# A change to a kernel

A Trainium2 kernel in Tile. Each change is traced through the code before it is run; then its result is given, and at the end why.

## The inputs

From the reference program:

~~~python
D_MODEL = 2048
BATCH = 1
SEQ = 256
DEPTH = 2
CHUNK = 64
MIX_A = D_MODEL
MIX_B = D_MODEL
MIX = MIX_A + MIX_B
H_A = 8
DV_A = MIX_A // H_A
DK_A = DV_A // 2
QK_A = H_A * DK_A
H_B = 8
DB = MIX_B // H_B
CONV_W = 4
LRU_C = 8.0
EPS = 1e-6
SEG_SIZES = [2 * QK_A, MIX_A, MIX_A, MIX_A, H_A, H_A, MIX_B, MIX_B]
SPLIT_AT = [int(s) for s in np.cumsum(SEG_SIZES)[:-1]]
N_IN = int(sum(SEG_SIZES))
kernel_name = "hymba_style_mlstm_rglru_trunk"
_drawn_inputs = setup_inputs
def setup_inputs(seed: int = 0) -> dict:
    key = jax.random.key(seed)
    ks = jax.random.split(key, 20)
    f32 = jnp.float32
    n = lambda k, shp: jax.random.normal(k, shp, f32)
    u_lam = jax.random.uniform(ks[13], (DEPTH, MIX_B), f32, 0.9, 0.999)
    s_lam = u_lam ** (1.0 / LRU_C)
    return {
        "x": n(ks[0], (BATCH, SEQ, D_MODEL)),
        "norm_g": 1.0 + 0.02 * n(ks[1], (DEPTH, D_MODEL)),
        "w_in": n(ks[2], (DEPTH, D_MODEL, N_IN)) * (D_MODEL ** -0.5),
        "i_bias": 0.1 * n(ks[3], (DEPTH, H_A)),
        "f_bias": jnp.linspace(3.0, 6.0, H_A, dtype=f32)[None, :] + 0.1 * n(ks[4], (DEPTH, H_A)),
        "qk_conv": n(ks[5], (DEPTH, CONV_W, 2 * QK_A)) * (CONV_W ** -0.5),
        "head_norm_g": 1.0 + 0.02 * n(ks[6], (DEPTH, MIX_A)),
        "lru_conv_w": n(ks[7], (DEPTH, CONV_W, MIX_B)) * (CONV_W ** -0.5),
        "lru_conv_b": 0.02 * n(ks[8], (DEPTH, MIX_B)),
        "w_a": n(ks[9], (DEPTH, H_B, DB, DB)) * (DB ** -0.5),
        "b_a": 0.02 * n(ks[10], (DEPTH, MIX_B)),
        "w_x": n(ks[11], (DEPTH, H_B, DB, DB)) * (DB ** -0.5),
        "b_x": 0.02 * n(ks[12], (DEPTH, MIX_B)),
        "lam": jnp.log(s_lam) - jnp.log1p(-s_lam),
        "w_out": n(ks[14], (DEPTH, MIX, D_MODEL)) * (MIX ** -0.5),
        "final_g": 1.0 + 0.02 * n(ks[15], (D_MODEL,)),
    }
def setup_inputs(seed=0):
    import zlib
    import numpy as np
    out = dict(_drawn_inputs(seed))
    spreads = {}
    factors = {'i_bias': 27.637, 'head_norm_g': 4.782, 'b_a': 64.0, 'b_x': 39.946, 'final_g': 7.561}
    for name, (base, spread) in spreads.items():
        noise = np.random.default_rng([zlib.crc32(name.encode()), seed]).standard_normal(out[name].shape)
        drawn = base * np.exp(spread * noise) if base else spread * noise
        out[name] = __import__('jax').numpy.asarray(drawn.astype(out[name].dtype))
    for name, factor in factors.items():
        out[name] = (out[name] * factor).astype(out[name].dtype)
    return out
~~~

## The kernel

This version passes the check below. Parts that the changes do not touch are left out, as marked.

~~~python
from collections import deque
from contextlib import ExitStack
import concourse.bass as bass
import concourse.tile as tile
from concourse import mybir
from concourse.masks import make_identity
from concourse._compat import with_exitstack
F32 = mybir.dt.float32
F32R = mybir.dt.float32r
AF = mybir.ActivationFunctionType
ALU = mybir.AluOpType
AX = mybir.AxisListType
PSUM = bass.MemoryType.PSUM
P = 128
D = 2048
T = 256
KT = D // P
DEPTH = 2
NH = 8
NG = 4
EPS = 1e-6
DK_SCALE = 128.0 ** -0.5
C_QK, C_V, C_O, C_Z, C_XB, C_ZB = 0, 2048, 4096, 6144, 8208, 10256
O_NG, O_HG, O_QKW, O_LW, O_LB, O_BA, O_BX, O_LAM, NPAR = 0, 16, 32, 96, 160, 176, 192, 208, 224
AHEAD = 3
LANDING = 4
BORDER = 7
def _nunits(item):
    return {"in": 4, "out": 2, "gate": 1, "last": 8}[item[0]]
def _sequence():
    def units(item):
        return [(item, j) for j in range(_nunits(item))]
    seq = []
    for l in range(DEPTH):
        for g in range(NG):
            fill = [("out", l, g - 1, c) for c in range(4)] if g > 0 else []
# ... lines 37 to 44 left out
            seq += us
        if l + 1 < DEPTH:
            u = [u for c in range(4) for u in units(("out", l, NG - 1, c))]
            seq += [u[i] for i in (0, 2, 1, 3, 4, 5, 6, 7)]
# ... lines 49 to 51 left out
def _plan():
    return list(dict.fromkeys(item for item, _ in _sequence()))
def _blocks():
    at, n = {}, 0
    for item in _plan():
        for j in range(_nunits(item)):
            at[item, j] = n
            n += 1
    return at
def _by_channel(l, kind, g):
    return (kind, g) == ("zb", NG - 1)
@with_exitstack
def tile_trunk(ctx, tc, x, xt, par, gw, gb, ws, final_g, out):
    nc = tc.nc
    V, S, G, PE = nc.vector, nc.scalar, nc.gpsimd, nc.tensor
    const = ctx.enter_context(tc.tile_pool(name="const", bufs=1))
    wraw = ctx.enter_context(tc.tile_pool(name="wraw", bufs=3))
    wsp = ctx.enter_context(tc.tile_pool(name="wsp", bufs=4))
    act = ctx.enter_context(tc.tile_pool(name="act", bufs=1))
    work = ctx.enter_context(tc.tile_pool(name="work", bufs=1))
    small = ctx.enter_context(tc.tile_pool(name="small", bufs=2))
    dram = ctx.enter_context(tc.tile_pool(name="dram", bufs=1, space=bass.MemoryType.DRAM))
    psum = ctx.enter_context(tc.tile_pool(name="psum", bufs=1, space=PSUM))
    st = {"nload": 0, "credit": 0.0, "nprep": 0, "pair": 0, "aux": 0}
    def aux(name):
        st["aux"] = 1 - st["aux"]
        return psum.tile([P, 512], F32, tag=f"aux{st['aux']}", name=name, bufs=2)
    def new_acc():
        st["pair"] = 1 - st["pair"]
        return psum.tile([P, 2, 512], F32, tag=f"acc{st['pair']}", name="acc")
    warm = const.tile([P, 1], F32, name="warm")
    V.memset(warm, 0.0)
    S.copy(out=warm, in_=warm)
    xd = [dram.tile([P, 2, 512], F32, name=f"x_d{c}") for c in range(4)]
    def new_x_acc():
        st["xa"] = act.tile([P, 2, D], F32, tag="xacc", name="x_acc")
    def load_x_acc():
        new_x_acc()
        for c in range(4):
            nc.sync.dma_start(out=st["xa"][:, :, 512 * c : 512 * c + 512], in_=xd[c])
    def store_x(c):
        S.dma_start(out=xd[c], in_=st["xa"][:, :, 512 * c : 512 * c + 512])
# ... lines 94 to 97 left out
    pars = const.tile([P, DEPTH, NPAR], F32, name="pars")
    S.dma_start(out=pars[:, 0, 0:16], in_=par[:, 0:16])
    S.dma_start(out=pars[:, 0, 16:NPAR], in_=par[:, 16:NPAR])
    S.dma_start(out=pars[:, 1, :], in_=par[:, NPAR : 2 * NPAR])
    XTAGS = ("sA", "sC", "sD", "sE")
    def load_xt(c, b):
        if b == 0:
            xT_parts.append(work.tile([P, 4, T], F32, tag=XTAGS[c], name=f"xp{c}"))
        k = 4 * c + 2 * b
        nc.sync.dma_start(out=xT_parts[c][:, 2 * b : 2 * b + 2, :], in_=xtv[:, k : k + 2, :])
    def load_x(c):
        if c == 0:
            nc.sync.dma_start(out=gbs, in_=gb.rearrange("h (l c) -> h l c", l=DEPTH))
            for l in range(DEPTH):
                nc.sync.dma_start(out=gwr[l], in_=gw[l])
            new_ss()
        cs = slice(512 * c, 512 * c + 512)
        nc.sync.dma_start(out=st["xa"][:, :, cs], in_=xv[:, :, cs])
    def use_x(c):
        square_sum(c)
        store_x(c)
        if c == 3:
            st["x_in"] = True
    gbs = const.tile([NH, DEPTH, 2], F32, name="gbs")
    gwr = [small.tile([P, KT, 16], F32, tag="gwr", name=f"gwr{l}") for l in range(DEPTH)]
    ident = const.tile([P, P], F32, name="ident")
    make_identity(nc, ident)
    ones = const.tile([P, P], F32, name="ones")
    G.memset(ones, 1.0)
    epst = const.tile([P, 1], F32, name="epst")
    G.memset(epst, EPS)
    def tt_(o, a, b, op):
        return V.tensor_tensor(out=o, in0=a, in1=b, op=op)
    def stt(o, a, s, b, op0, op1):
        return V.scalar_tensor_tensor(out=o, in0=a, scalar=s, in1=b, op0=op0, op1=op1)
    def ts_(o, a, s1, op0, s2=None, op1=None):
        if s2 is None:
            return V.tensor_scalar(out=o, in0=a, scalar1=s1, scalar2=None, op0=op0)
        return V.tensor_scalar(out=o, in0=a, scalar1=s1, scalar2=s2, op0=op0, op1=op1)
    def log1p_exp_half(x_, tl):
        z = tl("z")
        stt(z, x_, -1.0, x_, ALU.mult, ALU.min)
        S.activation(out=z, in_=z, func=AF.Exp)
        d = tl("d")
        ts_(d, z, 2.0, ALU.add)
        V.reciprocal(out=d, in_=d)
        s = tl("s")
# ... lines 145 to 147 left out
        p = d
        ts_(p, s2, 1.0 / 15, ALU.mult)
        for c in (13, 11, 9, 7, 5, 3):
            stt(p, p, 1.0 / c, s2, ALU.add, ALU.mult)
        stt(p, p, 1.0, s, ALU.add, ALU.mult)
        return p
    sp4 = const.tile([P, DEPTH, 16], F32, name="sp4")
    sp8 = const.tile([P, DEPTH, 16], F32, name="sp8")
    lam = pars[:, :, O_LAM : O_LAM + 16]
    def tl_lam(nm):
        return small.tile([P, DEPTH, 16], F32, tag=f"lam_{nm}", name=f"lam_{nm}", bufs=1)
    def lam_gen():
        ql = log1p_exp_half(lam, tl_lam)
        nl = tl_lam("n")
        ts_(nl, lam, -4.0, ALU.mult, 0.0, ALU.max)
        stt(sp4, ql, 8.0, nl, ALU.mult, ALU.add)
        ts_(sp8, sp4, -2.0, ALU.mult)
        yield 1.5
    def order(ins, prev):
        tc.add_manual_dep(ins.ins, prev.ins.name,
                          mybir.DependencyInfo(mybir.DependencyClass.NoSync, mybir.DependencyReason.DATA),
                          reason="one table load for each group of functions")
    bg = deque()
    timed = []
    def pump(budget):
        st["credit"] = min(st["credit"] + budget, budget)
        i = 0
        while i < len(bg) and st["credit"] > 0:
# ... lines 176 to 180 left out
            if c is None:
                break
            if c == "wait":
                i += 1
            else:
                st["credit"] -= c
    def require(key):
        i = 0
        while key not in st:
            i = step(i)
    def step(i):
        i %= len(bg)
        try:
            return i + 1 if next(bg[i]) == "wait" else 0
        except StopIteration:
            del bg[i]
            return 0
    def drain():
        i = 0
        while bg:
            i = step(i)
    halves = []
    seq, blocks = _sequence(), _blocks()
    def load_unit(hf):
        n = st["nload"]
        st["nload"] += 1
        item, j = hf["at"]
        raw = hf["box"]["raw"] = wraw.tile([P, 2048], F32, tag="raw", name="raw")
        if n < 4:
# ... lines 210 to 224 left out
    def add_unit(mms, before=None, after=None, paired=False, own=None):
        box = {}
        halves.append([dict(box=box, i=i, mm=mms[i], split=None, paired=paired, own=own and own[i],
                            before=before if i == 0 else None, after=after if i == 1 else None) for i in range(2)])
    def prepare(hf):
        n = st["nprep"]
        if hf["i"] == 0:
            if n < 4:
                split_xT(0, n, xT_parts[n], range(4 * n, 4 * n + 4))
            if 3 <= n < 7:
                use_x(n - 3)
        else:
            st["nprep"] += 1
        raw = hf["box"]["raw"]
        if hf["paired"]:
            r = raw.rearrange("p (s n) -> p s n", s=2)[:, :, 512 * hf["i"] : 512 * hf["i"] + 512]
        else:
            r = raw.rearrange("p (i n) -> p i n", i=4)[:, 2 * hf["i"] : 2 * hf["i"] + 2, :]
        if hf["own"]:
            H, L = hf["own"]()
        else:
            H = wsp.tile([P, 2, 512], F32R, tag="H", name="wH")
            L = wsp.tile([P, 2, 512], F32R, tag="L", name="wL")
        for o in ((slice(0, 1), slice(1, 2)) if n == 0 else (slice(0, 2),)):
            S.copy(out=H[:, o], in_=r[:, o])
            tt_(L[:, o], r[:, o], H.bitcast(F32)[:, o], ALU.subtract)
        hf["split"] = (H.rearrange("p s n -> p (s n)"), L.rearrange("p s n -> p (s n)"))
    def mm_a(acc, aH, aL, k0, first, last, paired=False):
        def f(H, L):
            cols = "p (s k c) -> p k s c" if paired else "p (k c) -> p k c"
            Hv = H.rearrange(cols, k=2, **({"s": 2} if paired else {}))
            Lv = L.rearrange(cols, k=2, **({"s": 2} if paired else {}))
            a_H, a_L, ps = aH(), aL(), acc()
            for k in range(2):
                kt = k0 + k
                for t in range(2):
                    tsl = slice(P * t, P * t + P)
                    s = first and k == 0
                    e = last and k == 1
                    o = ps[:, t, :].rearrange("p (s c) -> p s c", s=2) if paired else ps[:, t, :]
                    PE.matmul(o, a_H[:, kt, tsl], Hv[:, k], start=s, stop=False)
                    PE.matmul(o, a_H[:, kt, tsl], Lv[:, k], start=False, stop=False)
                    PE.matmul(o, a_L[:, kt, tsl], Hv[:, k], start=False, stop=e)
        return f
    def mm_b(acc, k0, first, last):
        def f(H, L):
            Hv = H.rearrange("p (k c) -> p k c", k=4)
            Lv = L.rearrange("p (k c) -> p k c", k=4)
            ps = acc()
            xs = st["x"]
            for W, part in ((Hv, 0), (Lv, 1)):
                for k in range(4):
                    moving = xs[:, k0 + k].rearrange("p a t -> p (a t)") if part == 0 else xs[:, k0 + k, 0, :]
                    for ct in range(2):
                        PE.matmul(ps[:, ct, T * part : 2 * T], W[:, k, P * ct : P * ct + P], moving,
                                  start=first and k == 0 and part == 0, stop=last and k == 3 and part == 1,
                                  skip_group_check=True)
        return f
    def chunk_in(l, kind, g, postfn, beforefn=None):
        def make_acc():
            box = {}
            def acc():
                if "t" not in box:
                    box["t"] = new_acc()
                return box["t"]
            return acc
        paired = kind in ("qk", "xb", "zb")
        if _by_channel(l, kind, g):
            for s_ in range(2):
                acc = make_acc()
                for u in range(2):
                    mms = [mm_b(acc, 8 * u + 4 * i, u == 0 and i == 0, u == 1 and i == 1) for i in range(2)]
                    add_unit(mms, after=(lambda acc=acc, s_=s_: postfn(acc(), s_)) if u == 1 else None)
        else:
            acc = make_acc()
            for u in range(4):
                mms = [mm_a(acc, lambda: st["x"][:, :, 0], lambda: st["x"][:, :, 1], 4 * u + 2 * i,
                            u == 0 and i == 0, u == 3 and i == 1, paired) for i in range(2)]
                add_unit(mms, before=(lambda u=u: beforefn(u)) if beforefn else None,
                         after=(lambda: postfn(acc())) if u == 3 else None, paired=paired)
    def bc(ap2, n):
        return ap2.unsqueeze(1).to_broadcast([P, n, T])
    def rms_stats(l):
        ss = st["ss"]
        ms = small.tile([P, 2], F32, tag="ms", name="ms")
        V.tensor_reduce(out=ms, in_=ss, axis=AX.X, op=ALU.add)
        rstd = small.tile([P, 2], F32, tag="rstd", name="rstd")
        S.activation(out=rstd, in_=ms, func=AF.Sqrt, bias=epst, scale=1.0 / D)
        V.reciprocal(out=rstd, in_=rstd)
        st["rstd", l] = rstd
    def rms_bcast(l):
        rstd = st["rstd", l]
        dg = work.tile([P, 2, P], F32, tag="sF", name="dg")
        for t in range(2):
            ts_(dg[:, t, :], ident, rstd[:, t : t + 1], ALU.mult)
        ps = aux("ps_rb")
        PE.matmul(ps[:, 0:T], ones, dg.rearrange("p t c -> p (t c)"), start=True, stop=True)
        rb = small.tile([P, T], F32, tag="rb", name="rb", bufs=1)
        V.tensor_copy(out=rb, in_=ps[:, 0:T])
        st["rb", l] = rb
    def new_ss():
        st["ss"] = small.tile([P, 2, 4], F32, tag="ss", name="ss", bufs=1)
    def square_sum(c):
        for t in range(2):
            junk = work.tile([P, 512], F32, tag="sF", name="junk")
            S.activation(out=junk, in_=st["xa"][:, t, 512 * c : 512 * c + 512], func=AF.Square,
                         accum_out=st["ss"][:, t, c : c + 1])
    def conv(x_, o, ct, wcol, l, bias):
        wv = pars[:, l, wcol : wcol + 4]
        if bias is None:
            S.activation(out=o[:, ct, :], in_=x_[:, ct, :], func=AF.Copy, scale=wv[:, 3:4])
        else:
            S.activation(out=o[:, ct, :], in_=x_[:, ct, :], func=AF.Identity, scale=wv[:, 3:4], bias=bias)
        for d in (1, 2, 3):
            stt(o[:, ct, d:T], x_[:, ct, 0 : T - d], wv[:, 3 - d : 4 - d], o[:, ct, d:T], ALU.mult, ALU.add)
    def new_tok():
        return work.tile([P, 4, 4, 2, 32], F32, tag="tok", name="tok")
    def by_block(tok, t):
        return tok[:, :, :, t, :].rearrange("p m c j -> p c m j")
    def to_channels(l, acc):
        require(("rstd", l))
        rstd = st["rstd", l]
        tok = new_tok()
        for t in range(2):
            S.activation(out=by_block(tok, t), in_=acc[:, t, :].rearrange("p (c m j) -> p c m j", c=4, m=4),
                         func=AF.Copy, scale=rstd[:, t : t + 1])
        return swapped(tok)
    def swapped(tok, blk=None):
        if blk is None:
            blk = work.tile([P, 4, 256], F32, tag="blk", name="blk")
        fr = work.tile([P, 4, 4, 2, 32], F32, tag="fr", name="fr", bufs=2)
        V.transpose(out=blk.rearrange("p m n -> p (m n)"), in_=tok.rearrange("p m c t j -> p (m c t j)"))
        moved = dram.tile([P, 4, 256], F32, tag="moved", name="moved", bufs=2)
        for a in range(4):
            nc.sync.dma_start(out=moved[:, a].rearrange("(m j) n -> j m n", m=4), in_=blk[32 * a : 32 * a + 32])
        G.dma_start(out=fr.rearrange("p a c t i -> p a (c t i)"), in_=moved)
        return fr
    def pieces(fr):
        return fr.rearrange("p a c t i -> p (c t) a i")
    def whole(t_):
        return t_.rearrange("p c (t a i) -> p (c t) a i", t=2, a=4)
    def split_channels(fr, scale, H, L):
        ch = new_tok().rearrange("p m c t j -> p m (c t j)")
        for ct in range(4):
            S.activation(out=ch[:, ct].rearrange("p (t a i) -> p t a i", t=2, a=4),
                         in_=fr[:, :, ct].rearrange("p a t i -> p t a i"), func=AF.Copy, scale=scale[:, ct : ct + 1])
        S.copy(out=H, in_=ch)
        tt_(L, ch, H.bitcast(F32), ALU.subtract)
    def joined(fr):
        ch = work.tile([P, 4, T], F32, tag="ch", name="ch")
        S.copy(out=whole(ch), in_=pieces(fr))
        return ch
    def evac_b(l, o, acc):
        require(("rb", l))
        S.copy(out=o, in_=acc[:, :, 0:T])
        tt_(o, o, acc[:, :, T : 2 * T], ALU.add)
        tt_(o, o, bc(st["rb", l], 2), ALU.mult)
        st["credit"] -= 1.2
    nG_d = [dram.tile([NH, T], F32, name=f"nG_d{l}") for l in range(DEPTH)]
    def gates(l):
        gr = gwr[l]
        st["gwp"] = []
        for i in range(2):
            gwp = act.tile([P, KT // 2, 104], F32R, tag=("yaH", "yaL")[i], name="gwp")
            G.memset(gwp.bitcast(F32), 0.0)
            kts = slice(8 * i, 8 * i + 8)
            for s in range(2):
                hs, ls = slice(32 * s, 32 * s + 8), slice(64 + 32 * s, 72 + 32 * s)
                S.copy(out=gwp[:, :, hs], in_=gr[:, kts, 8 * s : 8 * s + 8])
                tt_(gwp[:, :, ls], gr[:, kts, 8 * s : 8 * s + 8], gwp.bitcast(F32)[:, :, hs], ALU.subtract)
            st["gwp"].append(gwp)
    def gates_mm(l):
        ps = aux("ps_g")
        for kt in range(KT):
            PE.matmul(ps[0:104, :], st["gwp"][kt // 8][:, kt % 8, :], st["x"][:, kt].rearrange("p a t -> p (a t)"),
                      start=kt == 0, stop=kt == KT - 1)
        st["ps_g"] = ps
    def gates_gen(l):
        ps, rb = st["ps_g"], st["rb", l]
        scs = work.tile([P, 8, T], F32, tag="xcs", name="scs")
        def sc(nm):
            return scs[0:NH, "ifzsd".index(nm), :]
        gi, x_ = sc("i"), sc("f")
        t_ = sc("z")
        tt_(x_, ps[32:40, T : 2 * T], rb[32:40, :], ALU.mult)
        tt_(gi, ps[32:40, 0:T], rb[32:40, :], ALU.mult)
        tt_(x_, x_, gi, ALU.add)
        tt_(t_, ps[96:104, 0:T], rb[96:104, :], ALU.mult)
        stt(x_, x_, gbs[:, l, 1:2], t_, ALU.add, ALU.add)
        t_ = sc("s")
        tt_(gi, ps[0:8, 0:T], rb[0:8, :], ALU.mult)
        for rows, half in ((slice(0, 8), slice(T, 2 * T)), (slice(64, 72), slice(0, T))):
            tt_(t_, ps[rows, half], rb[rows, :], ALU.mult)
            tt_(gi, gi, t_, ALU.add)
        yield 0.6
        q = log1p_exp_half(x_, sc)
        yield 4
        ts_(q, q, -2.0, ALU.mult)
        stt(x_, x_, 0.0, q, ALU.min, ALU.add)
        Fc = sc("z")
        V.tensor_tensor_scan(out=Fc, data0=ones[0:NH, 0:1].to_broadcast([NH, T]), data1=x_, initial=0.0, op0=ALU.mult, op1=ALU.add)
        sT = scs[0:64, 5, :]
        G.memset(sT, 0.0)
        stt(sT[0:8, :], gi, gbs[:, l, 0:1], Fc, ALU.add, ALU.subtract)
        Gm = sc("s")
        V.tensor_tensor_scan(out=Gm, data0=sT[0:8, :], data1=sT[0:8, :], initial=0.0, op0=ALU.max, op1=ALU.max)
        stt(sT[32:40, :], Fc, -1.0, Gm, ALU.mult, ALU.subtract)
        nG = sc("d")
        ts_(nG, Gm, -1.0, ALU.mult)
        nc.gpsimd.dma_start(out=nG_d[l], in_=nG)
        st["sT"] = sT
        yield 3
    def gates_tr(l):
        sT = st["sT"]
        yield None
        yield None
        for _ in range(2 + 2 * l):
            yield "wait"
        pt = aux("ps_sT")
        for t in range(2):
            PE.transpose(out=pt[:, 64 * t : 64 * t + 64], in_=sT[:, P * t : P * t + P], identity=ident[0:64, 0:64])
        ptv = pt[:, 0:128].rearrange("p (t c) -> p t c", t=2)
        aT = small.tile([P, 2, NH], F32, tag="aT", name="aT", bufs=1)
        em = small.tile([P, 2, NH], F32, tag="em", name="em", bufs=1)
        V.tensor_copy(out=aT, in_=ptv[:, :, 0:8])
        S.activation(out=em, in_=ptv[:, :, 32:40], func=AF.Exp)
        st["aT", l], st["em", l] = aT, em
        yield 0.3
    def e_gen(l, g):
        nb = small.tile([P, 2, T], F32, tag="nb", name="nb", bufs=1)
        src = nG_d[l][2 * g : 2 * g + 2, :].rearrange("h t -> (h t)").partition_broadcast(P)
        nc.gpsimd.dma_start(out=nb.rearrange("p h t -> p (h t)"), in_=src)
        yield None
        yield None
        while ("aT", l) not in st:
            yield "wait"
        E = small.tile([P, 2, 384], F32, tag="E", name="E", bufs=1)
        aT = st["aT", l]
        for h in range(2):
            hd = 2 * g + h
            ts_(E[:, h, 0:256], nb[:, h, :], aT[:, 0, hd : hd + 1], ALU.add, 0.0, ALU.min)
            ts_(E[:, h, 256:384], nb[:, h, 128:256], aT[:, 1, hd : hd + 1], ALU.add, 0.0, ALU.min)
        yield 0.7
        S.activation(out=E, in_=E, func=AF.Exp)
        for h in range(2):
            for o in (0, 256):
                G.affine_select(out=E[:, h, o : o + 128], in_=E[:, h, o : o + 128], pattern=[[1, 128]],
                                compare_op=ALU.is_ge, fill=0.0, base=0, channel_multiplier=-1)
        st["E", l, g] = E
        yield 0.1
    def mm3(o, aH, aL, bH, bL, first=True, last=True):
        PE.matmul(o, aH, bH, start=first, stop=False)
        PE.matmul(o, aH, bL, start=False, stop=False)
        PE.matmul(o, aL, bH, start=False, stop=last)
    def o_post(l, g, acc):
        if g > 0:
            require(("lru", l, g - 1))
        so = work.tile([P, 2, 512], F32, tag="sA", name="so")
        require(("rstd", l))
        rstd = st["rstd", l]
        for t in range(2):
            S.activation(out=so[:, t, :], in_=acc[t], func=AF.Sigmoid, scale=rstd[:, t : t + 1])
        st["so", l, g] = so
    def v_post(l, g, acc):
        vH = work.tile([P, 2, 2, 258], F32R, tag="sB", name="vH")
        vL = work.tile([P, 2, 2, 258], F32R, tag="sF", name="vL")
        require(("rstd", l))
        rstd = st["rstd", l]
        G.memset(vH.bitcast(F32)[:, :, :, 256:258], 1.0)
        G.memset(vL.bitcast(F32)[:, :, :, 256:258], 0.0)
        for t in range(2):
            av = acc[t].rearrange("p (h c) -> p h c", h=2)
            S.activation(out=vH[:, t, :, 0:256], in_=av, func=AF.Copy, scale=rstd[:, t : t + 1])
            stt(vL[:, t, :, 0:256], av, rstd[:, t : t + 1], vH.bitcast(F32)[:, t, :, 0:256], ALU.mult, ALU.subtract)
        st["v", l, g] = (vH, vL)
    def qk_post(l, g, acc):
        bg.append(e_gen(l, g))
        fr = to_channels(l, acc)
        def gen():
            for _ in range(LANDING):
                yield "wait"
            ch = joined(fr)
            yield 0.3
            qc = work.tile([P, 4, T], F32, tag="c4", name="qc", bufs=2)
            sg = work.tile([P, 4, T], F32, tag="sC", name="qsg")
            for ct in range(4):
                conv(ch, qc, ct, O_QKW + 4 * (8 * (ct % 2) + 2 * g + ct // 2), l, None)
                yield 1.2
            S.activation(out=sg, in_=qc, func=AF.Sigmoid)
            tt_(qc, qc, sg, ALU.mult)
            yield 1.2
            q = work.tile([P, 4, 2, T], F32R, tag="qs", name="qks")
            S.copy(out=q[:, :, 0, :], in_=qc)
            tt_(q[:, :, 1, :], qc, q.bitcast(F32)[:, :, 0, :], ALU.subtract)
            yield 1.2
            for _ in range(3):
                yield "wait"
            while ("E", l, g) not in st or ("v", l, g) not in st:
                yield "wait"
            E, em, so, (vH, vL) = st["E", l, g], st["em", l], st["so", l, g], st["v", l, g]
            Pt = work.tile([P, 2, 384], F32, tag="Pt", name="Pt")
            for h in range(2):
                for b in range(2):
                    n_ = T - P * b
                    ps, ss_, ts__ = aux("ps_S"), slice(P * b, P * b + P), slice(P * b, T)
                    both = ps[:, 0 : 2 * n_].rearrange("p (a t) -> p a t", a=2)
                    PE.matmul(both, q[:, 2 * h + 1, 0, ss_], q[:, 2 * h, :, ts__], start=True, stop=False,
                              skip_group_check=True)
                    PE.matmul(ps[:, 0:n_], q[:, 2 * h + 1, 1, ss_], q[:, 2 * h, 0, ts__], start=False, stop=True,
                              skip_group_check=True)
                    part = slice(T * b, T * b + n_)
                    stt(Pt[:, h, part], ps[:, n_ : 2 * n_], DK_SCALE, E[:, h, part], ALU.mult, ALU.mult)
                    stt(E[:, h, part], ps[:, 0:n_], DK_SCALE, E[:, h, part], ALU.mult, ALU.mult)
                tt_(Pt[:, h, :], Pt[:, h, :], E[:, h, :], ALU.add)
                yield 1.0
            PH = work.tile([P, 2, 384], F32R, tag="sD", name="PH")
            PL = work.tile([P, 2, 384], F32R, tag="sC", name="PL")
            S.copy(out=PH, in_=Pt)
            tt_(PL, Pt, PH.bitcast(F32), ALU.subtract)
            yield 1.0
            for _ in range(3):
                yield "wait"
            hh = work.tile([P, 2, 2, 256], F32, tag="sE", name="hh")
            mv = small.tile([P, 2, 2, 2], F32, tag="mv", name="mv", bufs=1)
            for h in range(2):
                pns = []
                for t in range(2):
                    pns.append(aux("ps_n"))
                    o = pns[t][:, 0:258]
                    a = slice(P * t, P * t + P)
                    mm3(o, PH[:, h, a], PL[:, h, a], vH[:, 0, h, :], vL[:, 0, h, :], last=t == 0)
                    if t == 1:
                        mm3(o, PH[:, h, 256:384], PL[:, h, 256:384], vH[:, 1, h, :], vL[:, 1, h, :], first=False)
                for t in range(2):
                    pn = pns[t]
                    dn = small.tile([P, 1], F32, tag="dn", name="dn")
                    stt(dn, pn[:, 256:257], -1.0, em[:, t, 2 * g + h : 2 * g + h + 1], ALU.mult, ALU.max)
                    tt_(dn, dn, pn[:, 256:257], ALU.max)
                    V.reciprocal(out=dn, in_=dn)
                    stt(hh[:, t, h, :], pn[:, 0:256], dn, so[:, t, 256 * h : 256 * h + 256], ALU.mult, ALU.mult)
                    bs = small.tile([P, 6], F32, tag="bs", name="bs")
# ... lines 566 to 568 left out
            sd = small.tile([P, 2, 2], F32, tag="sd", name="sd", bufs=1)
            S.activation(out=sd, in_=mv[:, :, :, 1], func=AF.Sqrt, bias=epst)
            V.reciprocal(out=sd, in_=sd)
            for hd in range(2):
                for t in range(2):
                    ts_(hh[:, t, hd, :], hh[:, t, hd, :], mv[:, t, hd, 0:1], ALU.subtract, sd[:, t, hd : hd + 1],
                        ALU.mult)
            st["hn", l, g] = hh
            yield 1.0
        bg.append(gen())
    def z_post(l, g, acc):
        require(("hn", l, g))
        require(("rstd", l))
        rstd = st["rstd", l]
        sz = work.tile([P, 2, 512], F32, tag="sC", name="sz")
        za = work.tile([P, 2, 512], F32, tag="sD", name="za")
        for t in range(2):
            S.activation(out=sz[:, t, :], in_=acc[:, t, :], func=AF.Sigmoid, scale=rstd[:, t : t + 1])
            stt(za[:, t, :], acc[:, t, :], rstd[:, t : t + 1], sz[:, t, :], ALU.mult, ALU.mult)
        yH = act.tile([P, 4, T], F32R, tag="yaH", name="yaH")
        yL = act.tile([P, 4, T], F32R, tag="yaL", name="yaL")
        st["ya", l, g] = (yH, yL)
        def gen():
            hh = st["hn", l, g]
            tok = new_tok()
            for t in range(2):
                tt_(by_block(tok, t), hh[:, t].rearrange("p h (c m j) -> p (h c) m j", c=2, m=4),
                    za[:, t, :].rearrange("p (c m j) -> p c m j", c=4, m=4), ALU.mult)
            st["hz", l, g] = True
            fr = swapped(tok)
            yield 2.6
            for _ in range(LANDING):
                yield "wait"
            split_channels(fr, pars[:, l, O_HG + 4 * g : O_HG + 4 * g + 4], yH, yL)
            yield 1.2
            st["yT", l, g] = True
        bg.append(gen())
    def xb_post(l, g, acc):
        fr = to_channels(l, acc)
        def gen():
            for _ in range(LANDING):
                yield "wait"
            ch = joined(fr)
            yield 0.3
            xc = work.tile([P, 4, T], F32, tag="c4", name="xc", bufs=2)
            xs = work.tile([P, 4, 2, T], F32R, tag="xcs", name="xcs")
# ... lines 615 to 618 left out
            for b in range(2):
                sl_ = slice(2 * b, 2 * b + 2)
                S.copy(out=xs[:, sl_, 0, :], in_=xc[:, sl_, :])
                tt_(xs[:, sl_, 1, :], xc[:, sl_, :], xs.bitcast(F32)[:, sl_, 0, :], ALU.subtract)
# ... lines 623 to 625 left out
    def gate_half(l, g, which):
        def f(H, L):
# ... lines 628 to 630 left out
            o_t = work.tile([P, 4, T], F32, tag="sA" if which == 0 else "sB", name=f"gate{which}")
            for b in range(2):
                ps = aux("ps_gt")
                for j in range(2):
                    jl = slice(P * j, P * j + P)
                    o = ps[:, T * j : T * j + T]
                    for i in range(2):
                        ib = 2 * b + i
                        for W, a in ((Hv, 0), (Hv, 1), (Lv, 0)):
                            PE.matmul(o, W[:, ib, jl], xs[:, ib, a, :], start=j == 0 and i == 0 and W is Hv and a == 0,
                                      stop=i == 1 and W is Lv, skip_group_check=True)
                for j in range(2):
                    ct = 2 * b + j
                    off = (O_BA if which == 0 else O_BX) + 4 * g + ct
                    st["sig"] = S.activation(out=o_t[:, ct, :], in_=ps[:, T * j : T * j + T], func=AF.Sigmoid,
                                             bias=pars[:, l, off : off + 1])
            st["gate", which] = o_t
        return f
    def gate_post(l, g):
        def gen():
            xc, _ = st["xc", l, g]
            r, ig = st["gate", 0], st["gate", 1]
            Dt = work.tile([P, 4, T], F32, tag="sC", name="Dt")
            for ct in range(4):
                tix = 4 * g + ct
                e = S.activation(out=Dt[:, ct, :], in_=r[:, ct, :], func=AF.Exp, scale=sp8[:, l, tix : tix + 1])
                order(e, st["sig"])
                if ct % 2:
                    yield 0.7
            for ct in range(4):
                tix = 4 * g + ct
                S.activation(out=r[:, ct, :], in_=r[:, ct, :], func=AF.Tanh, scale=sp4[:, l, tix : tix + 1])
                if ct % 2:
                    yield 0.7
            a = work.tile([P, 4, T], F32, tag="sD", name="a")
            yield 0
            tt_(ig, ig, xc, ALU.mult)
            yield 1.1
            ts_(Dt, Dt, 0.5, ALU.mult, 0.5, ALU.add)
            yield 0.6
            stt(a, r, 1.0, Dt, ALU.add, ALU.mult)
            yield 1.1
            stt(Dt, a, 2.0, Dt, ALU.subtract, ALU.mult)
            yield 1.1
            S.activation(out=r, in_=r, func=AF.Sqrt, scale=4.0)
            ts_(a, Dt, -2.0, ALU.mult, -1.0, ALU.add)
            yield 0.6
            stt(ig, ig, -1.0, Dt, ALU.mult, ALU.mult)
# ... lines 679 to 681 left out
            for ct in range(4):
                V.tensor_tensor_scan(out=xc[:, ct, :], data0=a[:, ct, :], data1=ig[:, ct, :], initial=0.0,
                                     op0=ALU.mult, op1=ALU.add)
                yield 0.6
            st["lru", l, g] = True
        bg.append(gen())
    def zb_post(l, g, acc):
        fr = to_channels(l, acc)
        def gen():
            for _ in range(LANDING):
                yield "wait"
            while ("lru", l, g) not in st or ("hz", l, g) not in st:
                yield "wait"
            xc, _ = st["xc", l, g]
            sg = work.tile([P, 4, T], F32, tag="sE", name="zsg")
            zb = work.tile([P, 4, T], F32, tag="ch", name="zb")
            yH = act.tile([P, 4, T], F32R, tag="ybH", name="ybH")
            yL = act.tile([P, 4, T], F32R, tag="ybL", name="ybL")
            S.activation(out=whole(sg), in_=pieces(fr), func=AF.Sigmoid)
            tt_(whole(zb), whole(sg), pieces(fr), ALU.mult)
            yield 1.2
            tt_(zb, zb, xc, ALU.mult)
            yield 1.2
            for b in range(2):
                sl_ = slice(2 * b, 2 * b + 2)
                S.copy(out=yH[:, sl_, :], in_=zb[:, sl_, :])
                tt_(yL[:, sl_, :], zb[:, sl_, :], yH.bitcast(F32)[:, sl_, :], ALU.subtract)
                yield 0.6
            st["yb", l, g] = (yH, yL)
            st["ybT", l, g] = True
        bg.append(gen())
    def zb_post_c(l, g, acc, s_):
        if s_ == 0:
            require(("hz", l, g))
            st["zb", l, g] = work.tile([P, 4, T], F32, tag="sE", name="zb")
            yH = act.tile([P, 4, T], F32R, tag="ybH", name="ybH")
            yL = act.tile([P, 4, T], F32R, tag="ybL", name="ybL")
            st["yb", l, g] = (yH, yL)
        zb = st["zb", l, g]
        yH, yL = st["yb", l, g]
        sl_ = slice(2 * s_, 2 * s_ + 2)
        evac_b(l, zb[:, sl_, :], acc)
        def gen():
            xc, _ = st["xc", l, g]
            sg = work.tile([P, 2, T], F32, tag="sF", name="zsg")
            S.activation(out=sg, in_=zb[:, sl_, :], func=AF.Sigmoid)
            tt_(sg, zb[:, sl_, :], sg, ALU.mult)
            yield 0.6
# ... lines 730 to 733 left out
            if s_ == 1:
                st["ybT", l, g] = True
            yield 0.6
        bg.append(gen())
    def split_xT(l, c, src, kts):
        for j, kt in enumerate(kts):
            ng = pars[:, l, O_NG + kt : O_NG + kt + 1]
            xn = st["x_n"]
            S.activation(out=xn[:, kt, 0, :], in_=src[:, j, :], func=AF.Copy, scale=ng)
            stt(xn[:, kt, 1, :], src[:, j, :], ng, xn.bitcast(F32)[:, kt, 0, :], ALU.mult, ALU.subtract)
    def new_xT():
        st["x_n"] = act.tile([P, KT, 2, T], F32R, tag="x", name="x_s")
    def gate_before(l, g):
        require(("xc", l, g))
        if g == NG - 1:
            load_x_acc()
    def out_chunk(l, g, c):
        box = {}
        def acc():
            if "t" not in box:
                box["t"] = new_acc()
            return box["t"]
        cs = slice(512 * c, 512 * c + 512)
        def postfn():
            ps = acc()
            if g < NG - 1:
                stage = act.tile([P, 2, 512], F32, tag="stage", name="stage")
# ... lines 761 to 767 left out
            if c % 2:
                two = work.tile([P, 2, 1024], F32, tag="qs", name="tokblk")
# ... lines 770 to 781 left out
            def split():
                xn = st["x_n"][:, 4 * c : 4 * c + 4]
                split_channels(fr, pars[:, l + 1, O_NG + 4 * c : O_NG + 4 * c + 4], xn[:, :, 0, :], xn[:, :, 1, :])
                st["xT", l + 1, c] = True
            timed.append((st["n"] + BORDER, split))
        for half_src in range(2):
# ... lines 788 to 792 left out
    def layer_start(l):
        def before(u):
            if l > 0:
                st["x"] = st["x_n"]
                assert ("xT", l, u) in st
        return before
# ... lines 799 to 822 left out
    def last_out(l, g):
# ... lines 824 to 827 left out
        def load_fg():
            for i, tag in enumerate(("sA", "sC")):
                t_ = work.tile([P, 1024], F32, tag=tag, name=f"fg{i}")
                G.dma_start(out=t_, in_=final_g[1024 * i : 1024 * i + 1024].partition_broadcast(P))
                fg.append(t_)
        def acc(c, t):
            if (c, t) not in accs:
                if c < 2:
                    a = new_acc()
                    accs[c, 0], accs[c, 1] = a[:, 0, :], a[:, 1, :]
                else:
                    accs[c, t] = aux("acc_x")
            return accs[c, t]
        def products(o, kp, t, H, L, cs, start, stop):
            Hv = H.rearrange("p (k c) -> p k c", k=2)
            Lv = L.rearrange("p (k c) -> p k c", k=2)
            yH, yL = st["ya" if kp < 2 else "yb", l, g]
            tsl = slice(P * t, P * t + P)
            for k in range(2):
                kt = 2 * (kp % 2) + k
                PE.matmul(o, yH[:, kt, tsl], Hv[:, k, cs], start=start and k == 0, stop=False)
                PE.matmul(o, yH[:, kt, tsl], Lv[:, k, cs], start=False, stop=False)
                PE.matmul(o, yL[:, kt, tsl], Hv[:, k, cs], start=False, stop=stop and k == 1)
        def mms(kp, c, t, H, L):
            products(acc(c, t), kp, t, H, L, slice(0, 512), kp == 0, kp == (1 if (c, t) == (3, 1) else 3))
        def add(c, t, ps, at=0):
            xs = st["xa"][:, t, 512 * c + at : 512 * c + at + ps.shape[-1]]
            tt_(xs, xs, ps, ALU.add)
            return xs
        def square(xs, t, slot):
            junk = work.tile([P, 512], F32, tag="sF", name="junk")
            S.activation(out=junk[:, 0 : xs.shape[-1]], in_=xs, func=AF.Square,
                         accum_out=st["ssf"][:, t, slot : slot + 1])
        def add_in(c, t):
            xs = add(c, t, acc(c, t))
            square(xs, t, c)
            if c < 3:
                G.tensor_tensor(out=xs, in0=xs, in1=fg[c // 2][:, 512 * (c % 2) : 512 * (c % 2) + 512], op=ALU.mult)
        def last_columns():
            for b in range(2):
                cs = slice(256 * b, 256 * b + 256)
                ps = new_acc()[:, 0, 0:256]
                for kp in (2, 3):
                    products(ps, kp, 1, *kept[kp][3], cs, kp == 2, kp == 3)
                square(add(3, 1, ps, 256 * b), 1, 3 + b)
        def finish(t):
            ms = small.tile([P, 1], F32, tag="ms", name="ms")
            V.tensor_reduce(out=ms, in_=st["ssf"][:, t, 0 : 4 + t], axis=AX.X, op=ALU.add)
            rs = small.tile([P, 1], F32, tag="rs", name="rs")
            S.activation(out=rs, in_=ms, func=AF.Sqrt, bias=epst, scale=1.0 / D)
            V.reciprocal(out=rs, in_=rs)
            for c in (2, 0, 3, 1):
                cs = slice(512 * c, 512 * c + 512)
                xs = st["xa"][:, t, cs]
                if c == 3:
                    stt(xs, xs, rs, fg[1][:, 512:1024], ALU.mult, ALU.mult)
                elif c == 2:
                    ts_(xs, xs, rs, ALU.mult)
                else:
                    S.activation(out=xs, in_=xs, func=AF.Copy, scale=rs)
                (S if (c, t) == (1, 1) else nc.sync).dma_start(out=ov[:, t, cs], in_=xs)
        def half_fn(kp, c):
            def f(H, L):
                if kp == 0 and c == 0:
                    st["ssf"] = small.tile([P, 2, 5], F32, tag="ssf", name="ssf", bufs=1)
# ... lines 893 to 902 left out
                if c == 0:
                    early = small.tile([P, 1], F32, tag="early", name="early", bufs=1)
                    S.activation(out=early, in_=st["ssf"][:, 0, 0:1], func=AF.Sqrt)
                if c == 3:
                    add(3, 1, acc(3, 1))
# ... lines 908 to 915 left out
        def own(c):
            def f():
                if c == 0:
                    st["own"] = act.tile([P, 4, 2, 2, 512], F32R, tag="x", name="w_own")
                return st["own"][:, c, 0], st["own"][:, c, 1]
            return f
# ... lines 922 to 927 left out
    for item in dict.fromkeys(i for i, _ in seq):
# ... lines 929 to 939 left out
        units[item] = halves
    order_ = [dict(hf, at=(item, j)) for item, j in seq for hf in units[item][j]]
    nprep = 0
    for n, hf in enumerate(order_):
# ... lines 944 to 959 left out
def _units():
    sl = lambda a, n: slice(a, a + n)
    units = []
    def chunk(l, kind, g):
# ... lines 964 to 975 left out
    def out(l, g, c):
        for src in range(2):
            units.append([("w_out", l, (sl(2048 * src + 512 * g + 256 * i, 256), [sl(512 * c, 512)]))
                          for i in range(2)])
    for item in _plan():
# ... lines 981 to 987 left out
        else:
            _, l, g = item
            for kp in range(4):
                rows = sl(2048 * (kp // 2) + 512 * g + 256 * (kp % 2), 256)
                for c in (0, 2):
                    units.append([("w_out", l, (rows, [sl(512 * (c + i), 512)])) for i in range(2)])
    return units
def _layout(i):
    import numpy as np
    f = {k: np.asarray(v) for k, v in i.items()}
    def cols(a):
        return a.reshape(DEPTH, KT, P).transpose(2, 0, 1)
    def taps(a):
        return a.reshape(DEPTH, 4, KT, P).transpose(3, 0, 2, 1).reshape(P, DEPTH, KT * 4)
    par = np.concatenate([cols(f["norm_g"]), cols(f["head_norm_g"]), taps(f["qk_conv"]), taps(f["lru_conv_w"]),
                          cols(f["lru_conv_b"]), cols(f["b_a"]), cols(f["b_x"]), cols(f["lam"])], axis=2)
    x = f["x"].reshape(T, D)
    gw = f["w_in"][:, :, 8192:8208].reshape(DEPTH, KT, P, 16).transpose(0, 2, 1, 3)
    gb = np.stack([f["i_bias"], f["f_bias"]], axis=-1).transpose(1, 0, 2).reshape(NH, DEPTH * 2)
    units = _units()
    ws = np.empty((len(units), P, 2, 1024), np.float32)
    for n, u in enumerate(units):
        for i, (name, l, blocks) in enumerate(u):
# ... lines 1011 to 1013 left out
            else:
                rows, cols_ = blocks
                piece = np.concatenate([w[rows, c] for c in cols_], axis=1)
                piece = piece.reshape(-1, P, piece.shape[1])
            ws[n, :, i] = piece.transpose(1, 0, 2).reshape(P, 1024)
    return {"x": x, "xt": x.T, "par": par.reshape(P, DEPTH * NPAR), "gw": gw, "gb": gb,
            "ws": ws.reshape(len(units), P, 2048), "final_g": f["final_g"]}
def kernel(**inputs):
# ... lines 1022 to 1028 left out
    for name, a in _layout(inputs).items():
        a = _np.ascontiguousarray(a)
        arrays[f"in_{name}_dram"] = a
        args.append(nc.dram_tensor(f"in_{name}_dram", a.shape, _mybir.dt.from_np(a.dtype), kind="ExternalInput").ap())
    args.append(nc.dram_tensor("out_0_dram", (T, D), _mybir.dt.from_np(_np.dtype("float32")), kind="ExternalOutput").ap())
# ... lines 1034 to 1038 left out
~~~

## The check

Each version is built for the chip and then run in the instruction-level simulator with its race detector on. The run must end, and the outputs must be finite and agree with the reference within bounds. A version can fail by a data race, a semaphore race, a deadlock, NaN or inf, wrong values, a read of memory that it has not written, or a refusal by the build. The simulator fills memory that was never written with NaN and refuses most reads of bytes that still belong to an earlier tile. Tile gives a tile its slot at its first write; tiles of one tag take their slots in the order in which the code first writes them, while other ready work may be reordered; a deadlock over slots is found when the kernel is built.

## Change 1, to the kernel above

~~~diff
--- before.py
+++ after.py
@@ -312,15 +312,11 @@
         S.activation(out=rstd, in_=ms, func=AF.Sqrt, bias=epst, scale=1.0 / D)
         V.reciprocal(out=rstd, in_=rstd)
         st["rstd", l] = rstd
+    rb_d = [dram.tile([2, P], F32, name=f"rb_d{l}") for l in range(DEPTH)]
     def rms_bcast(l):
-        rstd = st["rstd", l]
-        dg = work.tile([P, 2, P], F32, tag="sF", name="dg")
-        for t in range(2):
-            ts_(dg[:, t, :], ident, rstd[:, t : t + 1], ALU.mult)
-        ps = aux("ps_rb")
-        PE.matmul(ps[:, 0:T], ones, dg.rearrange("p t c -> p (t c)"), start=True, stop=True)
         rb = small.tile([P, T], F32, tag="rb", name="rb", bufs=1)
-        V.tensor_copy(out=rb, in_=ps[:, 0:T])
+        G.dma_start(out=rb_d[l].rearrange("t p -> p t"), in_=st["rstd", l])
+        G.dma_start(out=rb, in_=rb_d[l].rearrange("t p -> (t p)").partition_broadcast(P))
         st["rb", l] = rb
     def new_ss():
         st["ss"] = small.tile([P, 2, 4], F32, tag="ss", name="ss", bufs=1)
@@ -432,7 +428,7 @@
         nG = sc("d")
         ts_(nG, Gm, -1.0, ALU.mult)
         nc.gpsimd.dma_start(out=nG_d[l], in_=nG)
-        st["sT"] = sT
+        st["sT"], st["sb"] = sT, scs[0:64, 6, :]
         yield 3
     def gates_tr(l):
         sT = st["sT"]
@@ -440,16 +436,19 @@
         yield None
         for _ in range(2 + 2 * l):
             yield "wait"
-        pt = aux("ps_sT")
-        for t in range(2):
-            PE.transpose(out=pt[:, 64 * t : 64 * t + 64], in_=sT[:, P * t : P * t + P], identity=ident[0:64, 0:64])
-        ptv = pt[:, 0:128].rearrange("p (t c) -> p t c", t=2)
-        aT = small.tile([P, 2, NH], F32, tag="aT", name="aT", bufs=1)
-        em = small.tile([P, 2, NH], F32, tag="em", name="em", bufs=1)
-        V.tensor_copy(out=aT, in_=ptv[:, :, 0:8])
-        S.activation(out=em, in_=ptv[:, :, 32:40], func=AF.Exp)
-        st["aT", l], st["em", l] = aT, em
+        sb = st["sb"]
+        V.transpose(out=sb, in_=sT)
+        sv = sb.rearrange("p (t a i) -> p t a i", t=2, a=4)
+        at = [small.tile([P, 2, NH], F32, tag=f"at{q_}", name=f"at{q_}", bufs=1) for q_ in range(2)]
+        for q_ in range(2):
+            for a in range(4):
+                rows = slice(32 * a, 32 * a + 32)
+                G.dma_start(out=at[q_][rows], in_=sv[32 * q_ : 32 * q_ + 32, :, a, 0:NH])
         yield 0.3
+        for _ in range(2):
+            yield "wait"
+        S.activation(out=at[1], in_=at[1], func=AF.Exp)
+        st["aT", l], st["em", l] = at
     def e_gen(l, g):
         nb = small.tile([P, 2, T], F32, tag="nb", name="nb", bufs=1)
         src = nG_d[l][2 * g : 2 * g + 2, :].rearrange("h t -> (h t)").partition_broadcast(P)
~~~

### Trace

1. Hunk by hunk.
 - `rms_bcast`: adds DRAM tiles `rb_d[l]`, [2, 128] fp32. Removes `dg` (tag sF), PSUM tile `ps_rb`, one matmul and the copy into `rb`. Two GpSimd-queue DMAs now fill `rb` (tag rb, one buffer).
 - `gates_gen`: also stores `st["sb"] = scs[0:64, 6, :]`, a view of the existing tile with tag xcs.
 - `gates_tr`: removes PSUM `ps_sT`, two PE transposes, the copy to `aT` and the Exp from PSUM. Adds a Vector transpose into `sb`, eight DMAs into `at0`/`at1` (tags at0, at1, one buffer each, [128, 2, 8]), two more "wait" yields, then an in-place Exp.

2. First DMA of `rms_bcast`: `G.dma_start(out=rb_d[l].rearrange("t p -> p t"), in_=st["rstd", l])`. The source `rstd` is [128, 2]; the destination view is [128, 2] with steps 1 and 128. Partition 0 writes DRAM elements 0 and 128, partition 64 writes 64 and 192, partition 127 writes 127 and 255. Each element is named once, so there is no overlapping write. The last dimension is not contiguous: the Trainium skill's DMA page says that this lowers to one descriptor per element. That makes 256 four-byte runs, far from a descriptor limit. It is slow, not illegal. Whether the builder wants a flag for such a pattern is not printed (kernel is partly left out), and no step can settle it.

3. Second DMA: `rb_d[l].rearrange("t p -> (t p)").partition_broadcast(P)` gives 256 elements on every partition, into `rb` [128, 256]. Value: `rb[q, 128*t + p] = rstd[p, t]`. The old product was `ones` transposed times `dg`, where `dg[p, t, c]` is `ident` scaled by `rstd[p, t]`, so column 128*t + c held `rstd[c, t]`. The two agree at columns 0, 127, 128 and 255. A repeated source is allowed by the DMA page; only a repeated destination is not.

4. Is the second DMA ordered behind the first? The same page warns that two DMAs on one queue are not ordered in completion, so the queue cannot close this. `rb_d[l]` is a pool tile of the DRAM pool, and both accesses go through it, so the framework records the read after write and waits on the completion semaphore. `rstd` is likewise a tile, whose last writer is `V.reciprocal(out=rstd, in_=rstd)`. Closed by the `dram.tile([2, P], ...)` allocation.

5. Do both layers' `rb_d` tiles collide? They are named `rb_d0` and `rb_d1`. Even in a shared slot, layer 0's broadcast read would have to finish before layer 1's write, and it is traced earlier; no later reader touches `rb_d0`. `rb` itself has one buffer: its readers are `gates_gen` and `evac_b` of layer 0, and the allocation sits where it sat before. No new lifetime arises.

6. Row 6 of `scs`: `scs` is [128, 8, 256]. `"ifzsd".index(nm)` gives 0 to 4, `sT` takes 5, and 6 is free. Partitions 0 to 63 match `sT`. The transpose reads all 64 rows of `sT`; are they all written? `G.memset(sT, 0.0)` covers 64 by 256, then rows 0:8 and 32:40 are overwritten. No unwritten byte is read.

7. Vector transpose: the skill's Vector page says it works on 32×32 blocks only, SBUF to SBUF. With [64, 256] there are 2 by 8 blocks, each transposed in place. So `sb[32q + i, 32b + j] = sT[32q + j, 32b + i]`. Viewing b as (t, a): `sv[32q + i, t, a, j] = sT[32q + j, 128t + 32a + i]`. One input, fp32, both views starting at partition 0; the shape is whole blocks.

8. The eight DMAs: `out=at[q_][rows]` is [32, 2, 8] at partitions 32a; `in_=sv[32*q_ : 32*q_+32, :, a, 0:NH]` is [32, 2, 8]. First trip q=0, a=0: `at0[i, t, h] = sT[h, 128t + i]`. Middle, q=0, a=2: `at0[64 + i, t, h] = sT[h, 128t + 64 + i]`. Last, q=1, a=3: `at1[96 + i, t, h] = sT[32 + h, 128t + 96 + i]`. The old `aT[p, t, h]` was `sT[h, 128t + p]`, and `em` came from columns 32:40. With p = 32a + i both agree. Four a-slices cover all 128 partitions, so nothing remains unwritten. Partitions step through dim 0 only on both sides.

9. Is the Exp ordered after the four DMAs into `at1`? `S.activation(out=at[1], in_=at[1], ...)` reads the tile that they write, so the framework puts waits there; the two "wait" yields are only pacing. The publication `st["aT", l], st["em", l] = at` unpacks a list of two, in the order aT, em. Nobody can pick up `em` before the Exp is traced, because it is published after it.

10. Code after the last yield: the generator ends with StopIteration after setting the keys. `step` catches that with `del bg[i]`. The pump lines are partly left out, but the printed `z_post` generator also sets a key after its final yield, so the form is exercised there.

11. Can the extra waits hang a `require`? `e_gen` loops on `("aT", l) not in st` with "wait", `step` then goes to `i + 1` modulo the length, so `gates_tr` is reached and needs two more visits. `z_post` runs `require(("hn", l, g))`, which rotates until done. Progress exists.

12. Slot xcs: all accesses of `scs` must finish before `xs` takes the slot. The last accesses are the DMAs reading `sb`, traced at the same point as the former PE transposes. The new waits come after them, so they do not lengthen that lifetime in the trace. What the later publication does to the order of first-group attention tiles (sC, sD, sE) depends on pump and _sequence, partly left out; `z_post`'s require still bounds it.

13. PSUM parity: two `aux` calls disappear per layer, so the tags still alternate and the parity returns after both. Each tag has two buffers. `ps_g` may land with different neighbours, but `gates_gen` reads it in its first stretch, before any yield. `last_out` takes four `acc_x`, two per tag under either parity. Total stays 4 + 4 banks.

14. Single-buffer `at0`/`at1` in layer 1: the last layer 0 readers are `e_gen` for g=3 and the attention generator. `z_post(0, 3)` requires `hn`, so their reads are traced before layer 1's gates work. Sizes equal those of `aT` and `em`, so space does not grow. Removing `dg` from sF shortens that tag's chain.

15. Weighing: index maps agree element by element, every byte is written before it is read, and new accesses all go through tracked tiles. The riskiest access is the DRAM round trip of `rstd`, closed by the `rb_d` tile dependency. Leftover doubt lies in the element-wise DMA's acceptance and in the shifted pacing. The forecast is a pass.

Verdict before the run: it passes the check (chance of passing: 79 in 100).

### Result

The version passed the check.

## Why change 1 passed

A near version deadlocked:

~~~text
DeadlockException: Deadlock detected!
Tile sb_6795 (needed by I-6796, InstStreamTranspose from kernel.py::440) is waiting for a slot of tag 'sF' of pool 'work' (bufs=1); all of that tag's slots are held by vL_6752.
Tile nb_7645 (needed by I-7646, InstDMACopy from kernel.py::455) is waiting for a slot of tag 'nb' (without tag= or offset=, a tile's tag is its name) of pool 'small' (bufs=1); all of that tag's slots are held by nb_6714.
Tile xcs_7139 (needed by I-7175, InstTensorCopy from kernel.py::620) is waiting for a slot of tag 'xcs' (without tag= or offset=, a tile's tag is its name) of pool 'work' (bufs=1); all of that tag's slots are held by scs_6610.
[cut]
~~~

From that version to this one:

~~~diff
--- before.py
+++ after.py
@@ -429,5 +429,5 @@
         ts_(nG, Gm, -1.0, ALU.mult)
         nc.gpsimd.dma_start(out=nG_d[l], in_=nG)
-        st["sT"] = sT
+        st["sT"], st["sb"] = sT, scs[0:64, 6, :]
         yield 3
     def gates_tr(l):
@@ -437,7 +437,7 @@
         for _ in range(2 + 2 * l):
             yield "wait"
-        sb = work.tile([64, 8, 32], F32, tag="sF", name="sb")
-        V.transpose(out=sb.rearrange("p b i -> p (b i)"), in_=sT)
-        sv = sb.rearrange("p (t a) i -> p t a i", t=2)
+        sb = st["sb"]
+        V.transpose(out=sb, in_=sT)
+        sv = sb.rearrange("p (t a i) -> p t a i", t=2, a=4)
         at = [small.tile([P, 2, NH], F32, tag=f"at{q_}", name=f"at{q_}", bufs=1) for q_ in range(2)]
         for q_ in range(2):
~~~

The place most easily broken is the storage for the transposed gates, because attention cannot run until it exists.

In the near version `sb` was a new tile with `tag="sF"`, one buffer, and its message says that `vL_6752` held that slot when the transpose needed it. `vL` is read by the `mm3` calls in `qk_post`. Those need `PH` and `PL`, hence `E`, and `e_gen` builds `E` from `aT`, which the DMAs fill from `sb`. So `sb` waited for `vL`, and `vL`, through `aT`, for `sb`. The other two lines look like followers: `nb_6714` waits for its reader, which needs `aT`, and `scs_6610` for the transpose that reads `sT`.

Here `scs[0:64, 6, :]` is a row of the tile that already holds the `xcs` slot, so the transpose asks for no new slot. `scs` can be released once the DMAs have read `sb`, and they wait for nothing behind the `vL` of their own layer. Row 6 is free: `"ifzsd"` uses 0 to 4 and `sT` row 5. The original kernel avoided this cycle by putting the transposes in PSUM with `aux("ps_sT")`. The deciding rule, one slot held until its tile's last reader, comes from the message and the code.

On a chip. No chip run of this version is shown, and a pass in the simulator leaves that open.

The trace in hindsight. Steps 6 and 12 decided it: row 6 lies in `scs`, and its last readers stand where the PE transposes stood. The trace never followed the cycle through `vL`, `PH`, `E` and `aT` that a new slot would close, so its reason is incomplete rather than wrong.

Step 11 is false in "needs two more visits": after `yield 0.3`, two resumptions give the two "wait" yields and a third publishes `aT` and `em`, so three. The progress argument stands.

The pass settles, for the simulator, the doubts of step 15: the element-wise `rstd` DMA was accepted and the shifted pacing found no deadlock. Steps 10, 12 and 13 leaned partly on left-out lines of `pump`, `_sequence` and `last_out`.

To carry over. When a change adds scratch on a path that later readers depend on, follow each holder of its tag to its last reader and check that this reader does not need the scratch; a free row of a tile already live on that path needs no new slot.
